# A change to a kernel

A Trainium2 kernel in raw Bass. Each change is traced through the code before it is run; then its result is given, and at the end why.

## The inputs

From the reference program:

~~~python
D_MODEL = 1024
BATCH = 1
SEQ = 128
DEPTH = 2
DEC_BATCH = 1
DEC_SEQ = 512
PAST_LEN = 128
GRID_W = 64
HEAD_DIM = 64
A_HEADS = 8
A_KV_HEADS = 2
B_HEADS = 8
NA_ROWS = 8
NA_COLS = 16
Q_BLOCK = 128
ROPE_THETA = 10000.0
D_INNER = 2 * D_MODEL
SSD_HEAD_DIM = 64
SSD_HEADS = D_INNER // SSD_HEAD_DIM
SSD_GROUPS = 4
SSD_STATE = 128
SSD_CONV = 5
SSD_CHUNK = 128
D_FF = 2816
N_MOD = 9
N_ATTN_LAYERS = (DEPTH + 1) // 2
N_SSD_LAYERS = DEPTH // 2
EPS = 1e-6
A_Q = A_HEADS * HEAD_DIM
A_KV = A_KV_HEADS * HEAD_DIM
B_W = B_HEADS * HEAD_DIM
ATTN_IN = A_Q + 2 * A_KV + 3 * B_W
ATTN_OUT = A_Q + B_W
SSD_BC = SSD_GROUPS * SSD_STATE
SSD_CONV_DIM = D_INNER + 2 * SSD_BC
SSD_IN = D_INNER + SSD_CONV_DIM + 2 * SSD_HEADS
kernel_name = "hybrid_flow_gqa_natten_ssd_macaron"
~~~

The reference program's inputs, by name, type and shape:

~~~text
x_prompt: float32 [1, 128, 1024]
x_sample: float32 [1, 512, 1024]
cache_attn_k: float32 [1, 1, 128, 2, 64]
cache_attn_v: float32 [1, 1, 128, 2, 64]
cache_na_k: float32 [1, 1, 128, 8, 64]
cache_na_v: float32 [1, 1, 128, 8, 64]
state_ssd_fwd: float32 [1, 1, 32, 64, 128]
state_ssd_bwd: float32 [1, 1, 32, 64, 128]
c: float32 [1, 1024]
c_ctx: float32 [1024]
w_mod: float32 [2, 1024, 9216]
b_mod: float32 [2, 9216]
norm_pre: float32 [2, 3, 1024]
norm_post: float32 [2, 3, 1024]
ffn_w_gate: float32 [2, 2, 1024, 2816]
ffn_w_up: float32 [2, 2, 1024, 2816]
ffn_w_down: float32 [2, 2, 2816, 1024]
attn_w_in: float32 [1, 1024, 2304]
attn_w_out: float32 [1, 1024, 1024]
attn_q_norm: float32 [1, 64]
attn_k_norm: float32 [1, 64]
na_rpb: float32 [1, 8, 15, 31]
ssd_w_in: float32 [1, 1024, 5184]
ssd_conv_w: float32 [1, 5, 3072]
ssd_conv_b: float32 [1, 3072]
ssd_dt_bias: float32 [1, 64]
ssd_a_log: float32 [1, 2, 32]
ssd_d: float32 [1, 32]
ssd_norm: float32 [1, 2048]
ssd_w_out: float32 [1, 2048, 1024]
~~~

## The kernel

This version passes the check below. Parts that the changes do not touch are left out, as marked.

~~~python
import concourse.bass as bass
from concourse import mybir
from contextlib import ExitStack
import numpy as np
F32 = mybir.dt.float32
F32R = mybir.dt.float32r
ACT = mybir.ActivationFunctionType
ALU = mybir.AluOpType
AXX = mybir.AxisListType.X
D = 1024
KD = D // 128
CTX, LAT = 128, 512
T = CTX + LAT
C = T // 2
# ... lines 15 to 19 left out
NMOD = 9
MT = NMOD * KD
HEADS = 8
HD = 64
BLK = T // 128
ZT, XT, BCT = 16, 16, 8
FIRST_MODS = 16
# ... lines 27 to 53 left out
    units = []
# ... lines 55 to 67 left out
    at, freed, tenant, events = 0, {"dve": 0, "act": 0}, {}, 0
# ... lines 69 to 75 left out
        u.before = [tenant[b] for b in u.banks if b in tenant]
# ... lines 77 to 91 left out
class Steps:
    def __init__(self, eng, sem):
        self.eng, self.sem, self.n = eng, sem, 0
# ... lines 95 to 97 left out
    def wait(self):
        self.eng.wait_ge(self.sem, self.n)
# ... lines 100 to 113 left out
def attention_jobs():
# ... lines 115 to 117 left out
    jobs = [Job(i, *k) for i, k in enumerate(kinds)]
    n, tenant = 0, {}
    for job in jobs:
        job.g0 = n
        job.before = []
        for q in range(len(job.groups)):
            job.before.append(tenant.get(q))
# ... lines 125 to 128 left out
def build(nc, d, subs):
    phases = [p for s in subs for p in phases_of(s)]
    units = units_of(phases)
# ... lines 132 to 137 left out
    mod_at, t = {}, FIRST_MODS
    for u in units:
        if not u.place[0] and u.p.name in ("guA", "guB", "dnA"):
            mod_at[u.u] = list(range(t, min(2 * MT, t + (2 if u.p.name == "dnA" and u.p.s == 0 else 1))))
# ... lines 142 to 145 left out
    with ctx:
        def sb(name, shape, dt=F32):
            return ctx.enter_context(nc.sbuf_tensor(name, shape, dt))
        def sem(name):
            return ctx.enter_context(nc.semaphore(name))
# ... lines 151 to 157 left out
        nbuf = sb("nbuf", [128, 6 * C])
        dg = sb("dg", [128, 2, C])
        mod = sb("mod", [128, 2 * MT, 2])
        bmod = sb("bmod", [128, 2 * MT, 2])
        npre = sb("npre", [128, 6, KD, 2])
        npost = sb("npost", [128, 6, KD, 2])
        ga = sb("ga", [128, KD, 2])
# ... lines 165 to 169 left out
        mraw = sb("mraw", [128, 2, D])
        A0 = (nc.sbuf_base + 31) // 32 * 32
        area = sb("area", [128, (AREA + 32) // 4])
        def at(name, shape, off, dt=F32):
            return nc.alloc_sbuf_tensor_at(name, shape, dt, offset=A0 + off)
# ... lines 175 to 180 left out
        first_products = at("first_products", [128, D], 81920)
        sc = (at("sc0", [128, D], 2 * HB), at("sc1", [128, D], 89600))
        cst = sb("cst", [128, 3 * 128])
        gqk = sb("gqk", [128, 2])
        ident, hones, rotm = cst[:, 0:128], cst[:, 128:256], cst[:, 256:384]
# ... lines 186 to 193 left out
        sqb = at("sqb", [128, 2, T], 76288)
        rsb = at("rsb", [128, 2, T], 81408)
        ptr = (at("ptr", [128, 2 * T], 86528), nbuf[:, 0:2 * T])
        turned = at("turned", [128, LAT], 86528)
# ... lines 198 to 203 stand in the diff
        cv = at("cv", [128, 2, T + 4], 66624)
        yh = at("yh", [128, KD, T], 40960, F32R)
        yl = at("yl", [128, KD, T], 0, F32R)
        dtt = at("dtt", [128, BLK, 64], 83968)
# ... lines 208 to 216 left out
        mflat = mraw[:, :, :].rearrange("p a b -> p (a b)")
        tri = mflat[:, 1280:1792].rearrange("p (k l) -> p k l", k=4)
        neg, ex, up = at("neg", [128, T], 71776), at("ex", [128, T], 74336), at("up", [128, T], 76896)
        sp_max, sp_ln = nbuf[:, T:2 * T], nbuf[:, 2 * T:3 * T]
# ... lines 221 to 223 left out
        cols_d = nbuf[:, T:3 * T].rearrange("p (j r) -> p j r", j=BLK)
        hi_rows = nbuf[:, 0:T]
# ... lines 226 to 231 left out
        em = mraw
# ... lines 233 to 236 left out
        xtok = nbuf[:, 0:1024].rearrange("p (b c) -> p b c", b=2)
        ssq = nbuf[:, 1024:1024 + T]
# ... lines 239 to 242 left out
        sf = at_m("sf", [128, 2048], 0)
        sbw = at_m("sbw", [128, 4, 2048], 8192)
        ey = sb("ey", [128, 2, 3])
        st = sb("st", [128, 4, 4, 2])
        P = ctx.enter_context(nc.psum_tensor("P", [128, 8, 512], F32))
# ... lines 248 to 253 stand in the diff
        freed = {"dve": sem("freed_dve"), "act": sem("freed_act")}
        mod_mac = sem("mod_mac")
        consts = sem("consts")
        sc_in = sem("sc_in")
        silu_c = sem("silu_c")
        own = sem("own")
# ... lines 260 to 268 left out
        rb_ready = [sem("rb_ready0"), sem("rb_ready1")]
# ... lines 270 to 273 left out
        fac_ready = sem("fac_ready")
# ... lines 275 to 344 left out
        y_evac = sem("y_evac")
        y_done = sem("y_done")
        y_high = sem("y_high")
        y_split = sem("y_split")
# ... lines 349 to 354 stand in the diff
            return P[:, u.banks[0]:u.banks[0] + 2, 0:C] if len(u.hs) == 2 else P[:, u.banks[0], 0:C]
        def tokens(ap, u):
            return two(ap) if len(u.hs) == 2 else half(ap, u.hs[0])
        def half(ap, h):
# ... lines 359 to 381 left out
        PRE, POST = 0, 1
# ... lines 383 to 390 left out
        ADDED = {PRE: (2, 4, 6), POST: (1, 2, 3, 4, 5, 6)}
        DIRECT = {PRE: (1, 3, 5, 7), POST: (7,)}
# ... lines 393 to 396 left out
        def sq_slot(h, k):
            i = 3 * h + (1 + k % 2 if k else 0)
            return nbuf[:, C * i:C * i + C]
        SIDES = (((0, 0, CTX), (1, CTX, C)), ((1, C, T),))
        SHIFT = {s: MT * (s // 3) + 3 * KD * (s % 3) for s in range(6)}
        UPDATE = {0: {1: (0, 1), 2: (2, 3)}, 1: {1: (0,), 2: (1,), 3: (2,), 4: (3,)}}
# ... lines 403 to 408 stand in the diff
        PRE_SPREAD = {0: (4, 4), 1: (6, 5)}
        @block.sync
        def _(sp):
            def load_conditions():
# ... lines 413 to 432 stand in the diff
                                 (vc[:, :], d["vc"]), (trig[:, :, :], d["trig"])):
# ... lines 434 to 440 stand in the diff
                sp.wait_ge(unit_done, p.u0)
                sp.dma_start(sbw[:, 3, :], d["s0"][1]).then_inc(st_in, 16)
                sp.dma_start(sf[:, :], d["s0"][0]).then_inc(st_in, 16)
                sp.wait_ge(lo_done, p.u0 + 2)
                for b in range(4):
                    sp.wait_ge(z_out[b], 16 * len(z_units[b::4]))
                for i, (j, g) in enumerate(ITEMS):
                    if i >= 2:
                        sp.wait_ge(y_done, i - 1)
                    sp.dma_start(zin[:, i % 2, :, :], d["zspill"][4 * g:4 * g + 4][:, :, chunk(j)].rearrange("f p t -> p f t")).then_inc(z_back[i % 2], 16)
                    if 1 <= i <= GROUPS:
                        for w in range(2):
                            k = 2 * (i - 1) + w
                            sp.wait_ge(s_done, len(PREPASS) + k + 1)
                            sp.dma_start(d["s_ctx"][w][:, 512 * (i - 1):512 * i], so[:, k % 4, :]).then_inc(st_out[k % 4], 16)
                sp.wait_ge(y_done, len(ITEMS))
            mods_due = sorted(mod_at)
            for u in units:
                p = u.p
                if p.name == "aout" and u.u == p.u0 + 6:
                    sp.wait_ge(unit_done, p.u0 + 1)
# ... lines 462 to 468 stand in the diff
                    ssd_inputs(p)
                for v in mods_due:
                    if v + 2 == u.u:
                        for t in mod_at[v]:
                            load_mod(t)
            sp.wait_ge(x_ready[0], KD * (last_sub + 1))
            sp.dma_start(d["y"][:, :, 0:C], x[:, :, 0:C]).then_inc(out_sem, 16)
            sp.wait_ge(x_ready[1], KD * (last_sub + 1))
            sp.dma_start(d["y"][:, :, C:T], x[:, :, C:T]).then_inc(out_sem, 16)
            for b in range(4):
                sp.wait_ge(st_out[b], 32)
            sp.wait_ge(kv_out, 32)
            sp.wait_ge(out_sem, 32)
        @block.gpsimd
        def _(pool):
            G = nc.gpsimd
            def add_square(kind, s, h, k):
# ... lines 486 to 489 left out
                G.tensor_tensor(sq_slot(h, 0), sq_slot(h, 0), sq_slot(h, k), ALU.add).then_inc(ssq_add[h], 1)
# ... lines 491 to 500 left out
            def both(i, hf):
                pool.wait_ge(e_done, 4 * i + 2 * hf + 2)
                m = em[:, i % 2, 512 * hf:512 * hf + 512]
                G.tensor_tensor(m, m, eb, ALU.add).then_inc(em_add, 1)
            def offs(i):
                pool.wait_ge(offm_done, i - GROUPS + 1)
                G.tensor_tensor(toff[:, i % 2, 0:512], toff[:, i % 2, 0:512], toff[:, i % 2, 512:1024], ALU.add).then_inc(off_sum, 1)
            def squares(i):
                j, g = ITEMS[i]
                pool.wait_ge(g_sq, i + 1)
                own_pool(G.tensor_tensor(sq4[:, 0:256], sq4[:, 0:256], sq4[:, 256:512], ALU.add))
                own_pool.wait()
                if g == 0:
                    G.tensor_tensor(ssq[:, chunk(j)], sq4[:, 0:128], sq4[:, 128:256], ALU.add).then_inc(g_add, 1)
                else:
                    own_pool(G.tensor_tensor(sq4[:, 0:128], sq4[:, 0:128], sq4[:, 128:256], ALU.add))
                    own_pool.wait()
                    pool.wait_ge(g_add, i)
                    G.tensor_tensor(ssq[:, chunk(j)], ssq[:, chunk(j)], sq4[:, 0:128], ALU.add).then_inc(g_add, 1)
# ... lines 520 to 536 left out
            def window(s, place, s_next):
                where, i = place
                if where == "L0" and 2 <= i:
                    add_square(POST, s, 0, i - 1)
                if where == "L1" and 2 <= i:
                    add_square(POST, s, 1, i - 1)
                if where == "L1" and s_next is not None:
                    for k in SQUARES[0].get(i, ()):
                        if k in ADDED[PRE]:
                            add_square(PRE, s_next, 0, k)
            for h in range(2):
                for k in ADDED[PRE]:
                    add_square(PRE, 0, h, k)
            for u in units:
# ... lines 551 to 553 left out
                if u.place[0] == "F0" and s:
                    for k in SQUARES[1].get(u.place[1], ()):
                        if k in ADDED[PRE]:
                            add_square(PRE, s, 1, k)
# ... lines 558 to 560 left out
        def _(act):
            def high(u):
                act.wait_ge(arrived[u.u % 2], 16 * (u.u // 2 + 1))
                if u.u >= SPLITS:
                    act.wait_ge(unit_done, u.u - SPLITS + 1)
                n = u.p.nk * 128
                nc.scalar.copy(wh[:, u.u % SPLITS, 0:n], raw[:, u.u % 2, 0:n]).then_inc(hi_done, 1)
            def square(kind, s, h, k):
# ... lines 569 to 576 left out
                elif k - 2 in DIRECT[kind]:
                    act.wait_ge(sq_sum[h], direct_before(kind, s) + DIRECT[kind].index(k - 2) + 1)
                src = x if kind == PRE else ft
                nc.scalar.square(sq_slot(h, k), half(src[:, k, :], h)).then_inc(sq_done[h], 1)
            def post_factor(s, k):
                act.wait_ge(fac_ready, 2 * s + 2)
# ... lines 583 to 586 left out
            def root(kind, s, h):
                if kind == POST and s == 4:
                    act.wait_ge(g_var[h], 1)
                    nc.scalar.activation(r3[:, h, 0, :], r3[:, h, 1, :], ACT.Sqrt).then_inc(rt_done[h], 1)
                    return
                act.wait_ge(tot_done[h], norm_no(kind, s) + 1)
                act.wait_ge(consts, 1)
                nc.scalar.activation(r3[:, h, 0, :], norm_total(kind, s, h), ACT.Sqrt, bias=eps[:, 0:1], scale=1.0 / D).then_inc(rt_done[h], 1)
            def shifted(s, h, k):
                act.wait_ge(t_done[h], KD * s + k + 1)
                for c, t0, t1 in SIDES[h]:
                    ins = nc.scalar.activation(xh[:, k, t0:t1], ft[:, k, t0:t1], ACT.Identity, bias=mod[:, SHIFT[s] + k, c:c + 1])
                ins.then_inc(xh_done[h], 1)
# ... lines 600 to 633 left out
            def head_root(k):
# ... lines 635 to 638 left out
                nc.scalar.activation(two(r), P[:, 6:8, 0:C], ACT.Ln, bias=eps[:, 0:1], scale=1.0 / HD).then_inc(hq_log, 1)
                act.wait_ge(hq_log, k + 1)
                nc.scalar.activation(r, r, ACT.Exp, scale=-0.5).then_inc(hq_root, 1)
# ... lines 642 to 650 left out
            def exps(job):
# ... lines 652 to 655 left out
                for h in range(2):
                    nc.scalar.activation(pb[:, i % 2, h, 0:job.n], score(job)[:, h, :], ACT.Exp, bias=st[:, 1, q, h:h + 1],
                                         scale=1.0 if job.kind[0] == "n" else HD ** -0.5,
                                         accum_out=st[:, 2, q, h:h + 1]).then_inc(p_done, 1)
            def shares(job):
                i, q = job.i, job.i % 4
                act.wait_ge(rc_done, i - 15)
                for h in range(2):
                    p = pb[:, i % 2, h, 0:job.n]
                    nc.scalar.activation(p, p, ACT.Copy, scale=st[:, 3, q, h:h + 1]).then_inc(pn_done, 1)
            def turn(job):
# ... lines 667 to 669 left out
                for q, group in enumerate(job.groups):
# ... lines 671 to 721 left out
            def scan():
# ... lines 723 to 746 left out
                for i in range(-1, len(ITEMS)):
                    nxt = i + 1
                    if nxt < len(ITEMS):
                        act.wait_ge(x_tr, len(PREPASS) + nxt + 1)
                        if nxt >= 2:
                            act.wait_ge(diag_done, nxt - 1)
                            act.wait_ge(xw_done, max(n for n, x in enumerate(STATES) if n >= len(PREPASS) and x[0:2] <= ITEMS[nxt - 2]) + 1)
# ... lines 754 to 757 left out
                    if nxt < len(ITEMS):
                        exps(nxt, 1)
                        if ITEMS[nxt][1] == 0:
                            tokens_of(ITEMS[nxt][0])
# ... lines 762 to 780 stand in the diff
                    high(units[u.u + 2])
                where, i = u.place
                if p.name == "ain" and not where:
                    prepare(i - AHEAD)
                if where == "L0" and i:
                    post_square(s, 0, units[p.u0 + i - 1], i - 1)
# ... lines 787 to 792 stand in the diff
                if s == 2 and p.name == "guA" and u.u == p.u0 + 2 * AHEAD:
                    act.wait_ge(sc_in, 64)
                    for c in range(2):
                        nc.scalar.activation(sc[c][:, :], sc[c][:, :], ACT.Silu).then_inc(silu_c, 1)
                if p.name in ("guA", "guB") and u.n % 2 == 0:
# ... lines 798 to 800 left out
                    nc.scalar.activation(tokens(sg[:, u.event % 2, :], u), acc(u), ACT.Silu).then_inc(sg_done, 1)
                elif p.name == "sx":
# ... lines 803 to 813 left out
                    nc.scalar.activation(xs[:, n, 0:CTX], cv[:, b, 0:CTX], ACT.Silu)
                    nc.scalar.activation(xs[:, n, CTX:T], cv[:, b, CTX + 4:T + 4], ACT.Silu).then_inc(xs_done, 1)
                elif p.name in ("sz", "szB"):
# ... lines 817 to 824 left out
                    nc.scalar.activation(z, acc(u), ACT.Silu).then_inc(freed["act"], len(u.hs))
                    act.wait_ge(freed["act"], u.freed)
                    nc.scalar.activation(z, z, ACT.Copy, scale=gvec[:, n:n + 1]).then_inc(z_scaled, 1)
# ... lines 828 to 837 left out
            root(POST, last_sub, 1)
        @block.vector
        def _(dve):
# ... lines 841 to 844 left out
            def low(u):
                dve.wait_ge(arrived[u.u % 2], 16 * (u.u // 2 + 1))
                dve.wait_ge(hi_done, u.u + 1)
                n = u.p.nk * 128
                V.tensor_tensor(wl[:, u.u % SPLITS, 0:n], raw[:, u.u % 2, 0:n],
                                wh[:, u.u % SPLITS, 0:n].bitcast(F32), ALU.subtract).then_inc(lo_done, 1)
            def spread(kind, s, h):
                if kind == POST and s == 4:
                    dve.wait_ge(tot_done[h], norm_no(kind, s) + 1)
                    dve.wait_ge(g_eps, 1)
                    V.scalar_tensor_tensor(r3[:, h, 1, :], norm_total(kind, s, h), 1.0 / D, ey[:, h, :], ALU.mult, ALU.add).then_inc(g_var[h], 1)
                dve.wait_ge(rt_done[h], norm_no(kind, s) + 1)
                me(V.reciprocal(r3[:, h, 1, :], r3[:, h, 0, :]))
                me.wait()
                V.tensor_tensor(dg[:, h, 0:256].rearrange("p (b c) -> p b c", b=2), bc_mid(ident, 2), bc_last(r3[:, h, 1, 0:2], 128), ALU.mult)
                V.tensor_scalar(dg[:, h, 256:C], ident[:, 64:128], r3[:, h, 1, 2:3], None, ALU.mult).then_inc(dg_done[h], 1)
            def update(s, h, pair):
                dve.wait_ge(rb_ready[h], norm_no(POST, s) + 1)
                k = 2 * pair
                scale = norm_scale(POST, s, h)
                f2 = ft[:, k:k + 2, C * h:C * h + C]
                if h == 0:
                    dve.wait_ge(fac_done, KD * s + k + 2)
                    me(V.tensor_tensor(f2, f2, bc_mid(scale, 2), ALU.mult))
                else:
                    for j in (k, k + 1):
                        me(V.scalar_tensor_tensor(half(ft[:, j, :], h), half(ft[:, j, :], h), gp[:, j, 1:2], scale,
                                                  ALU.mult, ALU.mult))
                me.wait()
                x2 = x[:, k:k + 2, C * h:C * h + C]
                V.tensor_tensor(x2, x2, f2, ALU.add).then_inc(x_ready[h], 2)
            def normed(s, h, k):
                dve.wait_ge(rb_ready[h], norm_no(PRE, s) + 1)
                for c, t0, t1 in SIDES[h]:
                    ins = V.scalar_tensor_tensor(ft[:, k, t0:t1], x[:, k, t0:t1], ga[:, k, c:c + 1],
                                                 norm_scale(PRE, s, h)[:, t0 - C * h:t1 - C * h], ALU.mult, ALU.mult)
                ins.then_inc(t_done[h], 1)
            def lows(s, h, k):
                dve.wait_ge(xh_done[h], KD * s + k + 1)
                for c, t0, t1 in SIDES[h]:
                    ins = V.scalar_tensor_tensor(xl[:, k, t0:t1], ft[:, k, t0:t1], mod[:, SHIFT[s] + k, c:c + 1],
                                                 xh[:, k, t0:t1].bitcast(F32), ALU.add, ALU.subtract)
                ins.then_inc(xn_ready[h], 1)
            def window0(s, i):
                if i == 0:
                    spread(POST, s, 0)
                for pair in UPDATE[0].get(i, ()):
                    update(s, 0, pair)
                if s < last_sub:
                    if i == PRE_SCALE[0]:
                        spread(PRE, s + 1, 0)
                    for pair in NORMED[0].get(i, ()):
                        normed(s + 1, 0, 2 * pair)
                        normed(s + 1, 0, 2 * pair + 1)
                        if pair:
                            lows(s + 1, 0, 2 * pair - 2)
                            lows(s + 1, 0, 2 * pair - 1)
            def window1(s, i):
                if i == 0:
                    lows(s, 0, KD - 2)
                    lows(s, 0, KD - 1)
                    spread(POST, s - 1, 1)
                for pair in UPDATE[1].get(i, ()):
                    update(s - 1, 1, pair)
                if i == PRE_SCALE[1]:
                    spread(PRE, s, 1)
                for pair in NORMED[1].get(i, ()):
                    normed(s, 1, 2 * pair)
                    normed(s, 1, 2 * pair + 1)
                    if pair:
# ... lines 915 to 925 stand in the diff
            def head_norm(k):
                dve.wait_ge(attn_in, 16 * 4)
                dve.wait_ge(hq_root, k + 1)
                V.scalar_tensor_tensor(pt[:, k, :], pt[:, k, :], gqk[:, k // 4:k // 4 + 1], rsb[:, k % 2, :],
                                       ALU.mult, ALU.mult).then_inc(hq_norm, 1)
            def rope(k):
# ... lines 932 to 935 left out
                me.wait()
                dve.wait_ge(at_free, k + 1)
                V.tensor_tensor(pt[:, k, CTX:T], pt[:, k, CTX:T], turned[:, :], ALU.add).then_inc(roped, 1)
# ... lines 939 to 947 left out
            def front(job):
# ... lines 949 to 951 left out
                if job.kind == "nl":
# ... lines 953 to 955 left out
                    me(V.tensor_tensor(score(job)[:, :, 0:2 * WIN], score(job)[:, :, 0:2 * WIN], table, ALU.add))
                    me.wait()
                me(V.reduce_max(mx, score(job), AXX))
                me.wait()
                V.tensor_scalar(nm, mx, -1.0 if job.kind[0] == "n" else -HD ** -0.5, None, ALU.mult).then_inc(nm_done, 1)
            def shares(job):
# ... lines 962 to 968 left out
                me.wait()
# ... lines 970 to 972 left out
            def take(job):
                i = job.i
                o = P[:, out_bank(job), 0:128]
                if job.kind == "nl":
                    o = o.rearrange("p (c r) -> p r c", r=8)
                    hi, lo = [grid(m[:, job.to, CTX:T])[:, :, 16 * job.b:16 * job.b + 16] for m in (xh, xl)]
                else:
                    hi, lo = [queries(m[:, job.to, :], job) for m in (xh, xl)]
# ... lines 981 to 983 left out
                V.tensor_tensor(lo, o, hi.bitcast(F32), ALU.subtract).then_inc(o_done, 1)
# ... lines 985 to 993 left out
            def decays(m):
                if m == 0:
# ... lines 996 to 1000 left out
                    me.wait()
                    V.tensor_tensor(ng, ng, v, ALU.min).then_inc(sp_dve, 1)
                    dve.wait_ge(sp_act, 1)
                    V.tensor_scalar(u, e, 1.0, None, ALU.add).then_inc(sp_dve, 1)
                    dve.wait_ge(sp_dve, 2)
                    me(V.tensor_scalar(ng, u, -1.0, 1e-30, ALU.add, ALU.max))
                    me.wait()
                    me(V.tensor_scalar(v, ng, 1e-30, None, ALU.is_equal))
                    me(V.reciprocal(ng, ng))
                    me.wait()
                    dve.wait_ge(sp_act, 2)
                    me(V.tensor_tensor(ng, ng, ln, ALU.mult))
                    me.wait()
                    me(V.tensor_tensor(ng, ng, v, ALU.add))
                    me.wait()
                    me(V.tensor_tensor(ng, ng, e, ALU.mult))
                    me.wait()
                    me(V.tensor_tensor(v, ng, mx, ALU.add))
                    me.wait()
                    V.memset(tick[:, 0:1], 0.0).then_inc(sp_dve, 1)
                if m == 2:
                    dve.wait_ge(dt_tr, 1)
                    me(V.tensor_copy(dtt[:, :, :], P[:, 7, 0:320].rearrange("p (j h) -> p j h", j=BLK)))
                    me.wait()
# ... lines 1025 to 1029 left out
                    me.wait()
# ... lines 1031 to 1045 left out
                if m in (5, 6):
# ... lines 1047 to 1050 left out
                    me.wait()
                    me(V.scalar_tensor_tensor(rows, hi, kmask[:, 1:2], rows, ALU.mult, ALU.add))
                    me.wait()
                    me(V.tensor_scalar(lk[:, t, :], rows, kmask[:, 2:3], kmask[:, 3:4], ALU.mult, ALU.add))
                    me.wait()
                    V.tensor_scalar(rows, rows, kmask[:, 3:4], kmask[:, 2:3], ALU.mult, ALU.add).then_inc(rows_done, 1)
            def scan():
                heads = lambda ap: ap.rearrange("p (h q) -> p h q", h=GH)
                def weighted(n, src):
# ... lines 1060 to 1062 left out
                    V.tensor_tensor(heads(xw[:, n % 2, :]), heads(src), bc_last(wdt[:, w, j, GH * g:GH * g + GH], HD),
                                    ALU.mult).then_inc(xw_done, 1)
                def take(n):
# ... lines 1066 to 1075 left out
                    if w == 0:
                        src = dst = sf[:, cols]
                        bank = 7
                    else:
                        src, dst = sbw[:, j - 1, cols], sbw[:, j - 2, cols]
                        bank = 4 if n % 2 else 7
                    dve.wait_ge(s_done, n) if n else None
                    me(V.tensor_tensor(heads(dst), heads(src), decay, ALU.mult))
                    me.wait()
                    V.tensor_tensor(dst, dst, P[:, bank, :], ALU.add).then_inc(s_done, 1)
# ... lines 1086 to 1095 left out
                def products(i, hf):
# ... lines 1097 to 1101 left out
                def take_y(i):
                    j, g = ITEMS[i]
                    dve.wait_ge(diag_done, i + 1)
                    for q in range(4):
                        y = xs[:, 4 * g + q, chunk(j)]
                        ins = V.scalar_tensor_tensor(y, y, dvec[:, 4 * g + q:4 * g + q + 1], P[:, 6, 128 * q:128 * q + 128], ALU.mult, ALU.add)
# ... lines 1108 to 1112 left out
                def takes(i):
                    for n, x in enumerate(STATES):
# ... lines 1115 to 1118 left out
                for i in range(-1, len(ITEMS)):
# ... lines 1120 to 1122 left out
                    if nxt < len(ITEMS):
# ... lines 1124 to 1135 left out
                        products(nxt, 0)
                        for n, x in enumerate(STATES):
# ... lines 1138 to 1140 left out
                        products(nxt, 1)
# ... lines 1142 to 1150 left out
                        dve.wait_ge(y_split, f - KD + 1)
                    V.tensor_tensor(l[:, k, :], xs[:, f, :], h[:, k, :].bitcast(F32), ALU.subtract).then_inc(y_split, 1)
            def gated_floor():
                dve.wait_ge(g_tot, 1)
# ... lines 1155 to 1170 stand in the diff
                m0 = SHIFT[s] + 2 * KD
# ... lines 1172 to 1187 stand in the diff
                if where == "L0" and i == 0:
                    post_factor(s)
                    if s < last_sub:
                        pre_factor(s + 1)
                if where == "L1":
# ... lines 1193 to 1199 stand in the diff
                    low(units[u.u + 2])
                if p.name == "ain" and not where:
                    prepare(i - AHEAD)
                if p.name == "sx" and u.u == p.u0:
                    dve.wait_ge(ssd_in, 64)
                    me(V.memset(pad[:, :, :], 0.0))
                    me.wait()
# ... lines 1207 to 1210 left out
                if p.name in ("guA", "guB"):
                    if n % 2:
# ... lines 1213 to 1216 left out
                        t, hi, lo = tokens(ht[:, :], u), tokens(hh[:, m, :], u), tokens(hl[:, m, :], u)
# ... lines 1218 to 1221 left out
                        V.tensor_tensor(lo, t, hi.bitcast(F32), ALU.subtract).then_inc(h_ready, 1)
# ... lines 1223 to 1236 left out
                elif p.name in ("dnB", "soutB"):
                    V.tensor_tensor(tokens(ft[:, n, :], u), tokens(ft[:, n, :], u), acc(u), ALU.add).then_inc(freed["dve"], len(u.hs))
                elif p.name == "sx":
# ... lines 1240 to 1243 left out
                    for k in range(5):
                        src = pad[:, b, k:k + T + 4]
                        if k == 0:
                            V.tensor_scalar(cv[:, b, :], src, w[:, 0:1], w[:, 5:6], ALU.mult, ALU.add).then_inc(freed["dve"], 2)
                            dve.wait_ge(freed["dve"], u.freed)
                        else:
                            ins = V.scalar_tensor_tensor(cv[:, b, :], src, w[:, k:k + 1], cv[:, b, :], ALU.mult, ALU.add)
# ... lines 1251 to 1260 left out
                elif p.name == "sdt":
                    V.tensor_scalar(two(dtr[:, :]), acc(u), dtb, None, ALU.add).then_inc(freed["dve"], 2)
                if p.name == "soutA" and n == 2:
                    gated_floor()
                for t in mod_at.get(u.u, ()):
                    dve.wait_ge(silu_c, 2 if s < 2 else 4)
                    mod_tile(t)
                if p.name == "ain" and u.u == p.u1 - 1:
                    attention(p)
            spread(POST, last_sub, 1)
            for pair in range(KD // 2):
# ... lines 1272 to 1278 stand in the diff
                    ins = nc.tensor.matmul(norm_total(kind, s, h)[:, b:b + 1], sq_slot(h, k)[:, c0:c0 + 128], ones[:, 0:1],
                                           start=start and b == 0, stop=stop and b == 2)
                return ins
            def total(kind, s, h, k):
                first = k == DIRECT[kind][0]
# ... lines 1284 to 1291 left out
            def spread(kind, s, h):
                scale = norm_scale(kind, s, h)
                pe.wait_ge(dg_done[h], norm_no(kind, s) + 1)
                nc.tensor.matmul(scale, ones[:, :], dg[:, h, :], start=True, stop=True).then_inc(rb_ready[h], 1)
            def window0(s, place):
                if place == POST_TOTAL[0]:
                    total(POST, s, 0, KD - 1)
                if place == POST_SPREAD[0]:
                    spread(POST, s, 0)
                if s < last_sub:
                    if place in PRE_DIRECT[0]:
                        total(PRE, s + 1, 0, PRE_DIRECT[0][place])
                    if place == PRE_SPREAD[0]:
                        spread(PRE, s + 1, 0)
            def window1(s, place):
                if place == POST_TOTAL[1]:
                    total(POST, s - 1, 1, KD - 1)
                if place == POST_SPREAD[1]:
                    spread(POST, s - 1, 1)
                if place in PRE_DIRECT[1]:
                    total(PRE, s, 1, PRE_DIRECT[1][place])
                if place == PRE_SPREAD[1]:
                    spread(PRE, s, 1)
            def unit(u):
                p, s = u.p, u.p.s
                rh, rl = {"dnA": (hh, hl), "dnB": (hh, hl), "soutB": (yh, yl)}.get(p.name, (xh, xl))
# ... lines 1318 to 1320 left out
                for k in range(p.nk):
# ... lines 1322 to 1332 left out
                    for tenth in range(10):
                        if min(p.nk - 1, tenth * p.nk // 10) == k:
# ... lines 1335 to 1344 left out
                            if u.place[0] == "F0" and s:
                                window1(s, (u.place[1], tenth))
                    for w, m in ((wh, rh), (wh, rl), (wl, rh)):
                        for i, h in enumerate(u.hs):
# ... lines 1349 to 1353 left out
            def scores_of(job):
# ... lines 1355 to 1362 left out
                if job.kind in ("gc", "nc"):
                    for h, rows in enumerate(halves):
                        ins = nc.tensor.matmul(score(job)[:, h, :], queries(pt[rows, job.tq, :], job), pt[rows, job.tk, 0:CTX], start=True, stop=True)
                else:
                    n = LAT if job.kind == "gl" else 2 * WIN
                    for h, rows in enumerate(halves):
# ... lines 1369 to 1452 left out
            mm = nc.tensor.matmul
            def decays(place, s):
# ... lines 1455 to 1460 left out
                if place == (3, 0):
# ... lines 1462 to 1465 left out
                    mm(P[:, 7, 0:320], ones[:, :], da[:, :, :].rearrange("p j h -> p (j h)"), start=True, stop=True).then_inc(dec_sum, 1)
# ... lines 1467 to 1486 left out
            def scan(last):
# ... lines 1488 to 1498 left out
                def state(n, bank):
                    j, g, w = STATES[n]
                    pe.wait_ge(xw_done, n + 1)
                    mm(P[:, bank, :], btok[:, 128 * g:128 * g + 128], xw[:, n % 2, :], start=True, stop=True).then_inc(s_sum, 1)
# ... lines 1503 to 1517 left out
                def products(j):
                    if j:
                        pe.wait_ge(m_done, 2 * GROUPS * j)
                    for g in range(GROUPS):
                        ins = mm(P[:, 3, 128 * g:128 * g + 128], xs[:, XT + g, chunk(j)], xs[:, XT + 4 + g, chunk(j)], start=True, stop=True)
                    ins.then_inc(cb_done, 1)
                def segments(i, hf):
# ... lines 1525 to 1529 left out
                    for w in range(2):
                        r = 64 * (g % 2) + 32 * w
                        mm(P[:, w, :], lk[r:r + 32, t, chunk(j)], rk[t][r:r + 32, 512 * hf:512 * hf + 512], start=True, stop=False)
                    for w in range(2):
                        ins = mm(P[:, w, :].rearrange("p (h l) -> p h l", h=4), identr, bc_mid(tmaskr[:, w, :], 4),
                                 start=False, stop=True)
                    ins.then_inc(seg_done, 1)
                def states_of(i):
                    j, g = ITEMS[i]
                    for n, x in enumerate(STATES):
# ... lines 1540 to 1543 left out
                for i in range(-1, len(ITEMS)):
# ... lines 1545 to 1547 left out
                    if nxt < len(ITEMS):
# ... lines 1549 to 1554 left out
                        if g == 0:
                            products(j)
                        segments(nxt, 0)
                        if j:
# ... lines 1559 to 1565 left out
                            for w in range(2):
                                ins = mm(P[:, 4 + w, :], xs[:, XT + 4 + g, chunk(j)], (sf if w == 0 else sbw[:, j - 1, :])[:, 512 * g:512 * g + 512],
# ... lines 1568 to 1570 left out
                    if i >= 0:
# ... lines 1572 to 1580 left out
                        for q in range(4):
                            pair = [(P[64 * v:64 * v + 64, 6, 128 * q:128 * q + 128], 2 * q + v) for v in range(2)]
                            for out, h in pair:
                                ins = mm(out, xtok[:, i % 2, 64 * h:64 * h + 64], em[:, i % 2, 128 * h:128 * h + 128], start=True, stop=(j == 0))
                            if j:
                                for out, h in pair:
                                    ins = mm(out, toff[:, i % 2, 64 * h:64 * h + 64], ident, start=False, stop=True)
# ... lines 1588 to 1590 left out
                        pe.wait_ge(s_done, len(PREPASS) + sum(1 for x in STATES[len(PREPASS):] if x[0] < j))
                        turn_b(j, 7)
            def gated_totals():
                pe.wait_ge(g_add, len(ITEMS))
                for h in range(2):
# ... lines 1596 to 1607 stand in the diff
                if u.p.name == "sx" and u.u == u.p.u1 - 1:
                    scan(u)
            total(POST, last_sub, 1, KD - 1)
            spread(POST, last_sub, 1)
def constants():
    i = np.arange(128)
    rot = np.zeros((128, 128), np.float32)
# ... lines 1615 to 1618 left out
    return np.concatenate([np.eye(128), (i[:, None] // 64 == i[None] // 64), rot], 1).astype(np.float32)
def rotary_tables():
    t = np.arange(LAT, dtype=np.int32)
    inv = (1.0 / (np.float32(10000.0) ** (np.arange(16, dtype=np.float32) / np.float32(16)))).astype(np.float32)
    f = np.arange(128)
    pos = np.where((f[:, None] % 64) < 32, t[None] // 64, t[None] % 64).astype(np.float32)
    ang = (pos * inv[f % 16][:, None]).astype(np.float32)
    return np.stack([np.cos(ang), np.sin(ang)], 1).astype(np.float32)
def neighbourhood_tables(rpb):
    r, c = np.arange(8), np.arange(16)
    out = np.full((HEADS, 16, 8, 3, 32, 8), NEG, np.float32)
    for w, (q0, k0) in enumerate(((0, 0), (16, 8), (48, 32))):
        first = np.clip(q0 + c - 8, 0, 48)
# ... lines 1632 to 1637 left out
def kernel(**inp):
# ... lines 1639 to 1643 left out
    def put(name, a):
        a = np.ascontiguousarray(a)
        arrays[name + "_d"] = a
        d[name] = nc.dram_tensor(name + "_d", a.shape, F32, kind="ExternalInput").ap()
    I = {k: np.asarray(v) for k, v in inp.items()}
    def feat(a):
        return a.T.reshape(-1, 128, a.shape[0]).transpose(1, 0, 2)
    def units(w):
# ... lines 1652 to 1657 stand in the diff
    put("npre", two(I["norm_pre"].reshape(6, KD, 128).transpose(2, 0, 1)))
    put("npost", two(I["norm_post"].reshape(6, KD, 128).transpose(2, 0, 1)))
    put("wmod", I["w_mod"].transpose(0, 2, 1).reshape(2 * MT, 128, D))
    gu = [np.stack([units(I["ffn_w_gate"][l, f]), units(I["ffn_w_up"][l, f])], 1).reshape(2 * FFT, 128, D)
          for l in range(2) for f in range(2)]
    put("wgu", np.concatenate(gu))
    KA = HALF[0] * 128
    put("wdA", np.concatenate([units(I["ffn_w_down"][l, f][:KA]) for l in range(2) for f in range(2)]))
    put("wdB", np.concatenate([units(I["ffn_w_down"][l, f][KA:]) for l in range(2) for f in range(2)]))
    a_in, a_out = I["attn_w_in"][0], I["attn_w_out"][0]
    pair = lambda a: a.reshape(2, 4, HD, -1).transpose(1, 0, 2, 3).reshape(8 * HD, -1)
    put("ain", units(np.concatenate([pair(a_in[:, :512].T).T, a_in[:, 512:]], 1)))
    put("aout", units(np.concatenate([pair(a_out[:512]), a_out[512:]])))
    put("gqk", np.stack([np.tile(I["attn_q_norm"][0], 2), np.tile(I["attn_k_norm"][0], 2)], 1))
    put("kc", np.concatenate([I["cache_attn_k"].reshape(128, 128), I["cache_na_k"].reshape(128, 512)], 1).T.reshape(5, 128, 128).transpose(1, 0, 2))
    put("vc", np.concatenate([I["cache_attn_v"].reshape(128, 128), I["cache_na_v"].reshape(128, 512)], 1))
    put("cst", constants())
    put("trig", rotary_tables())
    put("bias", neighbourhood_tables(I["na_rpb"][0]))
    s_in, s_out, di = I["ssd_w_in"][0], I["ssd_w_out"][0], 128 * ZT
    cdim = 128 * (XT + BCT)
    put("sz", units(s_in[:, :di]))
    put("sx", units(s_in[:, di:di + cdim]))
    put("sdt", units(np.pad(s_in[:, di + cdim:], ((0, 0), (0, 64)))))
    put("soutA", units(s_out[:D]))
    put("soutB", units(s_out[D:]))
    conv = np.concatenate([I["ssd_conv_w"][0], I["ssd_conv_b"]])
    put("cw", conv.reshape(6, XT + BCT, 128).transpose(2, 1, 0))
    per_tile = lambda a: a.reshape(XT, 128).T
    put("svec", np.concatenate([per_tile(np.repeat(I["ssd_d"][0], HD)), per_tile(I["ssd_norm"][0]),
                                np.tile(I["ssd_a_log"][0].reshape(1, 64), (128, 1)),
                                np.pad(I["ssd_dt_bias"][0], (0, 64))[:, None]], 1))
    put("s0", np.stack([I[n].reshape(2048, 128).T for n in ("state_ssd_fwd", "state_ssd_bwd")]))
    i = np.arange(128)
    a, b = i[:, None], i[None]
    put("tri", np.stack([a <= b, a >= b, a > b, a < b], 1).astype(np.float32))
    kind = i // 8 % 4
    marks = np.stack([kind % 2, 1 - 2 * (kind % 2), kind // 2, 1 - kind // 2], 1)
    put("scst", np.concatenate([np.where(a <= b, 0, NEG), np.where(a >= b, 0, NEG), i[:, None] % 8 == np.arange(8)[None], marks], 1).astype(np.float32))
# ... lines 1697 to 1702 left out
    y = r["y_d"].transpose(1, 0, 2).reshape(D, T).T
# ... lines 1704 to 1709 left out
~~~

## The check

Each version is built for the chip and then run in the instruction-level simulator with its race detector on. The run must end, and the outputs must be finite and agree with the reference within bounds. A version can fail by a data race, a semaphore race, a deadlock, NaN or inf, wrong values, a read of memory that it has not written, or a refusal by the build. The simulator fills memory that was never written with NaN and refuses most reads of bytes that still belong to an earlier tile. The race detector takes semaphore waits and drains, with what follows from them, as order. Queue order serves between TensorE's matmuls and transposes, except in the row-tile case below; on another engine it does not order a compute instruction's write after an earlier compute instruction's read, whatever the distance. It also counts as data races, when nothing orders them, two engines on one PSUM bank and 32-partition quadrant, reads included; two matmuls from different row tiles of one tiling mode into one bank and quadrant; and two Pool instructions in which different Q7 cores both read or both write the same 16 partitions, the cores being counted from each operand's start partition. A wait on an engine's compute instruction covers its earlier compute instructions. Most reads of SBUF or PSUM bytes last written under another tensor's name are refused, padding included.

## Change 1, to the kernel above

~~~diff
--- before.py
+++ after.py
@@ -198,6 +198,9 @@
         tb = (mraw[:, :, :].rearrange("p a b -> p (a b)")[:, 0:6 * 256], at("tb", [128, 6 * 256], 35840))
         def at_m(name, shape, off, dt=F32):
             return nc.alloc_sbuf_tensor_at(name, shape, dt, offset=M0 + off)
+        wshift = at("wshift", [128, KD, D], 0)
+        wscale = at_m("wscale", [128, KD, D], 0)
+        condf = at("condf", [128, KD, 2], 60416)
         xs = at("xs", [128, XT + BCT, T], 0)
         zb = at("zb", [128, 4, T], 51200)
         pad = at("pad", [128, 2, T + 8], 61440)
@@ -248,6 +251,12 @@
         arrived = [sem("arrived0"), sem("arrived1")]
         marrived = [sem("marrived0"), sem("marrived1")]
         in_sem = sem("in_sem")
+        x_in = sem("x_in")
+        condf_in = sem("condf_in")
+        condf_done = sem("condf_done")
+        shift_in = [sem("shift_in%d" % t) for t in range(KD)]
+        scale_in = [sem("scale_in%d" % t) for t in range(KD)]
+        scale_sum = sem("scale_sum")
         hi_done = sem("hi_done")
         lo_done = sem("lo_done")
         unit_done = sem("unit_done")
@@ -349,6 +358,8 @@
         pool_own = sem("pool_own")
         out_sem = sem("out_sem")
         block = ctx.enter_context(nc.Block())
+        def made(t):
+            return 2 * (t if t <= KD else t - KD)
         def two(ap):
             return ap.rearrange("p (b c) -> p b c", b=2)
         def acc(u):
@@ -403,6 +414,7 @@
         SQUARES = {0: {2: (0, 1, 2, 3), 3: (4, 5, 6, 7)}, 1: {2: (0, 1), 3: (2, 3), 4: (4, 5), 5: (6, 7)}}
         PRE_SCALE = {0: 4, 1: 6}
         NORMED = {0: {4: (0,), 5: (1,), 6: (2,), 7: (3,)}, 1: {6: (0,), 7: (1,), 8: (2,), 9: (3,)}}
+        FIRST_NORMED = {2: (0,), 3: (1,), 4: (2,), 5: (3,)}
         POST_TOTAL = {0: (0, 4), 1: (0, 5)}
         POST_SPREAD = {0: (1, 0), 1: (1, 2)}
         PRE_DIRECT = {0: {(2, 9): 1, (3, 0): 3, (3, 6): 5, (3, 9): 7}, 1: {(3, 4): 1, (4, 4): 3, (5, 4): 5, (6, 0): 7}}
@@ -413,20 +425,33 @@
                 for c in range(2):
                     sp.dma_start(sc[c][:, :], d["cond"][c]).then_inc(sc_in, 16)
             def load_mod(t):
-                if t >= 2:
-                    sp.wait_ge(mod_mac, 2 * (t - 1))
+                if t >= FIRST_MODS + 2:
+                    sp.wait_ge(mod_mac, made(t - 1))
                 sp.dma_start(mraw[:, t % 2, :], d["wmod"][t]).then_inc(marrived[t % 2], 16)
-            load_conditions()
-            for t in range(FIRST_MODS):
-                if t == 2:
-                    for dst, src in ((bmod[:, :, :], d["bmod"]), (npre[:, :, :, :], d["npre"]),
-                                     (npost[:, :, :, :], d["npost"]), (cst[:, :], d["cst"]), (x[:, :, :], d["x"])):
-                        sp.dma_start(dst, src).then_inc(in_sem, 16)
-                load_mod(t)
             def load_unit(u):
                 if u.u >= 2:
                     sp.wait_ge(lo_done, u.u - 1)
                 sp.dma_start(raw[:, u.u % 2, 0:u.p.nk * 128], d[u.p.w][u.p.w0 + u.n]).then_inc(arrived[u.u % 2], 16)
+            def load_shift(t):
+                sp.dma_start(wshift[:, t, :], d["wmod"][t]).then_inc(shift_in[t], 16)
+            def load_scale(t):
+                sp.dma_start(wscale[:, t, :], d["wscale"][t]).then_inc(scale_in[t], 16)
+            sp.dma_start(condf[:, :, :], d["condf"]).then_inc(condf_in, 16)
+            load_conditions()
+            load_shift(0)
+            load_scale(0)
+            load_shift(1)
+            for dst, src in ((bmod[:, :, :], d["bmod"]), (npre[:, :, :, :], d["npre"]),
+                             (npost[:, :, :, :], d["npost"]), (cst[:, :], d["cst"])):
+                sp.dma_start(dst, src).then_inc(in_sem, 16)
+            sp.dma_start(x[:, :, :], d["x"]).then_inc(x_in, 16)
+            for t in range(1, KD):
+                load_scale(t)
+                if t + 1 < KD:
+                    load_shift(t + 1)
+                if t == KD - 3:
+                    load_unit(units[0])
+            load_unit(units[1])
             def attention_inputs(p):
                 sp.wait_ge(unit_done, p.u0)
                 for dst, src in ((gqk[:, :], d["gqk"]), (kc[:, :, :], d["kc"]),
@@ -434,7 +459,7 @@
                     sp.dma_start(dst, src).then_inc(attn_in, 16)
             def ssd_inputs(p):
                 sp.wait_ge(unit_done, p.u0)
-                sp.wait_ge(mod_mac, 4 * MT)
+                sp.wait_ge(mod_mac, made(2 * MT))
                 for dst, src in ((tri[:, :, :], d["tri"]), (cw[:, :, :], d["cw"]), (svec[:, :], d["svec"]), (scst[:, :], d["scst"])):
                     sp.dma_start(dst, src).then_inc(ssd_in, 16)
             def ssd_states(p):
@@ -462,7 +487,8 @@
                     load_conditions()
                 if p.name == "soutA" and u.u == p.u0 + 2:
                     ssd_states(p)
-                load_unit(u)
+                if u.u >= 2:
+                    load_unit(u)
                 if p.name == "ain" and u.u == p.u0 + 8:
                     attention_inputs(p)
                 if p.name == "sz" and u.u == p.u0 + 2:
@@ -762,19 +788,22 @@
                 square_y(len(ITEMS) - 1)
                 for f in range(ZT):
                     nc.scalar.copy((xh if f < KD else yh)[:, f % KD, :], xs[:, f, :]).then_inc(y_high, 1)
+            act.wait_ge(condf_in, 16)
+            nc.scalar.activation(condf[:, :, :], condf[:, :, :], ACT.Silu).then_inc(condf_done, 1)
             act.wait_ge(sc_in, 32)
             for c in range(2):
                 nc.scalar.activation(sc[c][:, :], sc[c][:, :], ACT.Silu).then_inc(silu_c, 1)
-            act.wait_ge(in_sem, 16 * 5)
+            act.wait_ge(x_in, 16)
             for h in range(2):
                 for k in range(KD):
                     square(PRE, 0, h, k)
-                root(PRE, 0, h)
+            root(PRE, 0, 0)
             high(units[0])
-            high(units[1])
-            for h in range(2):
-                for k in range(KD):
-                    shifted(0, h, k)
+            for k in range(KD):
+                if k == KD // 2:
+                    high(units[1])
+                shifted(0, 0, k)
+            root(PRE, 0, 1)
             for u in units:
                 p, s = u.p, u.p.s
                 if u.u + 2 < len(units):
@@ -787,6 +816,10 @@
                     post_factor(s, i - 1)
                 if where == "L1":
                     window0(s, i, (p.name, s))
+                if where == "F0" and not s:
+                    for pair in FIRST_NORMED.get(i, ()):
+                        for k in (2 * pair, 2 * pair + 1):
+                            shifted(0, 1, k)
                 if where == "F0" and s:
                     last = phases_of(s - 1)[-1].name
                     window1(s, i, (last, s - 1))
@@ -915,11 +948,14 @@
                         lows(s, 1, 2 * pair - 2)
                         lows(s, 1, 2 * pair - 1)
             def mod_tile(t):
-                dve.wait_ge(marrived[t % 2], 16 * (t // 2 + 1))
+                if t < KD:
+                    dve.wait_ge(shift_in[t], 16)
+                else:
+                    dve.wait_ge(marrived[t % 2], 16 * ((t - FIRST_MODS) // 2 + 1))
                 if t:
-                    dve.wait_ge(mod_mac, 2 * t)
-                w = mraw[:, t % 2, :]
-                products = first_products[:, :] if t < FIRST_MODS else nbuf[:, 0:D]
+                    dve.wait_ge(mod_mac, made(t))
+                w = wshift[:, t, :] if t < KD else mraw[:, t % 2, :]
+                products = first_products[:, :] if t < KD else nbuf[:, 0:D]
                 for c in range(2):
                     V.scalar_tensor_tensor(products if c == 0 else w, w, 1.0, sc[c][:, :], ALU.mult, ALU.mult,
                                            accum_out=mod[:, t, c:c + 1]).then_inc(mod_mac, 1)
@@ -1155,16 +1191,25 @@
                 V.tensor_scalar(ey[:, :, :], P[:, 7, 0:6].rearrange("p (h b) -> p h b", h=2), EPS / (128 * ZT), EPS * EPS,
                                 ALU.mult, ALU.add).then_inc(g_eps, 1)
             dve.wait_ge(silu_c, 2)
-            for t in range(FIRST_MODS):
+            for t in range(KD):
                 mod_tile(t)
-            dve.wait_ge(in_sem, 16 * 5)
+                if t == KD - 2:
+                    dve.wait_ge(in_sem, 16 * 4)
+                    spread(PRE, 0, 0)
+            dve.wait_ge(x_in, 16)
             def with_bias(lo, n):
-                dve.wait_ge(mod_mac, 2 * (lo + n))
+                dve.wait_ge(mod_mac, made(lo + n))
                 me(V.tensor_tensor(mod[:, lo:lo + n, :], mod[:, lo:lo + n, :], bmod[:, lo:lo + n, :], ALU.add))
                 me.wait()
             def pre_factor(s):
                 m0 = SHIFT[s]
-                with_bias(m0, 2 * KD)
+                if s:
+                    with_bias(m0, 2 * KD)
+                else:
+                    with_bias(0, KD)
+                    dve.wait_ge(scale_sum, 1)
+                    me(V.tensor_tensor(mod[:, KD:2 * KD, :], P[:, 5, 0:2 * KD].rearrange("p (t c) -> p t c", c=2), bmod[:, KD:2 * KD, :], ALU.add))
+                    me.wait()
                 V.scalar_tensor_tensor(ga[:, :, :], mod[:, m0 + KD:m0 + 2 * KD, :], 1.0, npre[:, s, :, :],
                                        ALU.add, ALU.mult).then_inc(fac_ready, 1)
             def post_factor(s):
@@ -1172,16 +1217,16 @@
                 with_bias(m0, KD)
                 V.scalar_tensor_tensor(gp[:, :, :], mod[:, m0:m0 + KD, :], 1.0 if s % 3 == 1 else 0.5, npost[:, s, :, :],
                                        ALU.mult, ALU.mult).then_inc(fac_ready, 1)
+            low(units[0])
             pre_factor(0)
-            low(units[0])
-            low(units[1])
-            for h in range(2):
-                spread(PRE, 0, h)
-                for k in range(KD):
-                    normed(0, h, k)
-                    if k:
-                        lows(0, h, k - 1)
-                lows(0, h, KD - 1)
+            for k in range(KD):
+                normed(0, 0, k)
+                if k:
+                    lows(0, 0, k - 1)
+                if k == KD - 2:
+                    low(units[1])
+            lows(0, 0, KD - 1)
+            spread(PRE, 0, 1)
             for u in units:
                 p, s, n = u.p, u.p.s, u.n
                 where, i = u.place
@@ -1193,7 +1238,14 @@
                     window0(s, i)
                 if where == "F0" and s:
                     window1(s, i)
-                if where == "F1" and i == 0 and s:
+                if where == "F0" and not s:
+                    for pair in FIRST_NORMED.get(i, ()):
+                        normed(0, 1, 2 * pair)
+                        normed(0, 1, 2 * pair + 1)
+                        if pair:
+                            lows(0, 1, 2 * pair - 2)
+                            lows(0, 1, 2 * pair - 1)
+                if where == "F1" and i == 0:
                     lows(s, 1, KD - 2)
                     lows(s, 1, KD - 1)
                 if u.u + 2 < len(units):
@@ -1272,7 +1324,6 @@
                 update(last_sub, 1, pair)
         @block.tensor
         def _(pe):
-            pe.wait_ge(in_sem, 16 * 5)
             pe.wait_ge(consts, 1)
             def sq_total(kind, s, h, k, start, stop):
                 for b, c0 in enumerate((0, 128, 192)):
@@ -1596,12 +1647,25 @@
                     for b, c0 in enumerate((0, 128, 192)):
                         ins = mm(P[:, 7, 3 * h + b:3 * h + b + 1], ssq[:, C * h + c0:C * h + c0 + 128], ones[:, 0:1], start=True, stop=True)
                 ins.then_inc(g_tot, 1)
+            def scale(t):
+                pe.wait_ge(scale_in[t], 16)
+                for k in range(KD):
+                    ins = mm(P[:, 5, 2 * t:2 * t + 2], wscale[:, t, 128 * k:128 * k + 128], condf[:, k, :],
+                             start=(t == 0 and k == 0), stop=(t == KD - 1 and k == KD - 1))
+                if t == KD - 1:
+                    ins.then_inc(scale_sum, 1)
+            pe.wait_ge(condf_done, 1)
+            scale(0)
             for h in range(2):
-                for k in DIRECT[PRE]:
+                for n, k in enumerate(DIRECT[PRE]):
                     total(PRE, 0, h, k)
-            for h in range(2):
-                spread(PRE, 0, h)
+                    if n < 3:
+                        scale(1 + 3 * h + n)
+            spread(PRE, 0, 0)
+            scale(KD - 1)
             for u in units:
+                if u.u == 2:
+                    spread(PRE, 0, 1)
                 unit(u)
                 if u.p.name == "ain" and u.u == u.p.u1 - 1:
                     attention(u.p)
@@ -1652,6 +1716,8 @@
         K, N = w.shape
         return w.reshape(K // 128, 128, N // 128, 128).transpose(2, 1, 0, 3).reshape(N // 128, 128, K)
     put("x", feat(np.concatenate([I["x_prompt"][0], I["x_sample"][0]])))
+    put("condf", feat(np.stack([I["c_ctx"], I["c"][0]])))
+    put("wscale", units(I["w_mod"][0][:, D:2 * D]))
     put("cond", np.repeat(np.stack([I["c_ctx"], I["c"][0]])[:, None], 128, 1))
     two = lambda a: np.repeat(a[..., None], 2, axis=-1)
     put("bmod", two(I["b_mod"].reshape(2 * MT, 128).T))
~~~

### Trace

1. Hunks in order.
- 198: `wshift` at area bytes 0..32768, `wscale` at M0+0 (32768 bytes), `condf` at 60416 (64 bytes).
- 248: twenty new semaphores.
- 349: `made(t)`. 403: `FIRST_NORMED`.
- 413/434/462: new load order; `x` on `x_in`; `made` in waits; units 0 and 1 loaded early.
- 762/787: Act silus `condf`, delays half 1, and shifts it during F0.
- 915: `mod_tile` reads `wshift` for t<8.
- 1155/1172/1193: DVE makes eight tiles, takes the scales from P bank 5, defers half 1.
- 1272/1596: PE drops the `in_sem` wait, adds `scale(t)`, moves the spreads.
- 1652: host arrays `condf` and `wscale`.

2. Host layout. Does `scale(t)` compute the right product? `units(w)` gives [n, p, k·128+m] = w[128k+p, 128n+m]. `feat` of a [2,1024] stack gives [p,k,c]. The matmul has lhsT `wscale[:, t, 128k:128k+128]` and rhs `condf[:, k, :]`, so it sums w[128k+p, D+128t+m]·silu(c)[128k+p] into P[m,5,2t+c]. That is mod tile 8+t, matching `wmod` rows 1024+128t+m. Both operands are fp32 in SBUF and the output is fp32 in PSUM: legal. The values agree.

3. Bank 5 flags. `start` holds only at t=0,k=0. M=128 touches all four quadrants, so that matmul clears the whole bank's bits. For t=1, k=0 finds columns 2..3 clear and overwrites, setting bits; k=1..7 add. t=7 fills columns 14..15. The Trainium skill's PSUM page states exactly this idiom for groups in disjoint columns. Does a total interleave in bank 5 and clear it? The definition of `norm_total` is left out. `head_root` uses banks 6:8 and the gated totals bank 7, but that does not prove the norm bank; nothing printed points to bank 5.

4. Which scales run? `scale(0)`; then h=0, n=0..2 gives 1,2,3; h=1 gives 4,5,6; n=3 skips; after the spread, 7. All eight, and the last increments `scale_sum` to 1.

5. Bank 5 readers. DVE reads `P[:, 5, 0:16]` after `dve.wait_ge(scale_sum, 1)`. Can PE write bank 5 for a unit during that read? Unit 0 consumes xl produced by `lows(0,0,k)`, which sits after `pre_factor(0)` on DVE. Its `xn_ready` increment covers the earlier read. One PSUM input with `bmod` from SBUF is legal. Ordered.

6. `wscale` bytes. M0 is left out. `sf` plus `sbw` span 40960 bytes there, so 32768 fit. These bytes suit two of xh, xl, ft (20480 each). First writers of those: `normed` writes ft on DVE after `scale_sum`; `shifted` writes xh after `t_done`; `lows` follows. All lie behind the last scale matmul, so none overwrites a weight still being read. Later reads of xh half 0 follow full writes of that half under its own name.

7. `wshift` and `condf` bytes. With two HB buffers at 0 and `sc0` at 2·HB: eleven tiles of 2560 bytes give HB=28160, so `sc0` is 56320..60416 and `condf` starts where it ends. `first_products` is 81920..86016 and `sc1` 89600..93696: disjoint. The hidden-layer buffers overwrite `wshift` only in unit processing, after `with_bias(0, KD)` waited for `made(8)`=16. `condf` is written by DMA, rewritten by Act after `condf_in` 16, and read by PE after `condf_done`.

8. `mod_tile` counts. Tile 0: `shift_in[0]` 16. Tile 7: mod_mac ≥ 14. Tile 16: `made(16)`=16, and `marrived[0]` ≥ 16·(0//2+1)=16, its first load. Tile 17 uses `marrived[1]` 16; tile 18 `marrived[0]` 32. Load 18 waits `made(17)`=18, which is tile 16 done, same slot. End: `made(144)`=272 = 2·(8+128). `with_bias(16, 8)` needs 32 = 2·16 tiles. `with_bias(72,16)` needs 160 = 2·80. No call passes 9..15. A use of mod_mac in a left-out line cannot be checked.

The pair in `mod_tile` where c=1 writes `w` in place after c=0 read it keeps its exact form with the buffer swapped. If queue order failed it, the mraw form, which passes the check, would already have been flagged; the new buffer adds no further access between the two.

9. Removed waits on `in_sem`. DVE uses `ident` in `spread(PRE,0,0)` after waiting 64 at t=6; four DMAs give 64. `npre` and `bmod` are used later on the same engine. PE's later use of `cst` follows `dg_done[0]`, behind that wait. `x` is awaited by Act and by DVE before `normed`. Each new weight tile has its own semaphore, so partial counts cannot mix.

10. Start-up cycle? Act: condf, sc, sixteen squares, `root(PRE,0,0)`. The squares need PE totals. PE needs `condf_done`, `scale_in` and `sq_done` only, before `spread(PRE,0,0)`. DVE at t=6 waits `rt_done[0]`, which Act reaches. PE then spreads and runs `scale(7)`; `pre_factor(0)` proceeds. Nothing waits in a circle.

11. Half 0 by hand. DVE normed 0; normed 1, lows 0; ... normed 4, lows 3 needs xh_done 4, which Act gives with shifted 0..3. Act then does `high(units[1])`, needing only its DMA, and shifted 4. DVE k=6: normed 6, lows 5, `low(units[1])` needs hi_done 2, already passed by Act. Then lows 7, and `spread(PRE,0,1)` needs `root(PRE,0,1)`, which Act issues after shifted 7. Progress holds.

12. Half 1 in F0. PE spreads half 1 before unit 2; dg_done[1] comes before DVE's unit loop, so PE can pass. At i=2 normed 0,1; i=3 normed 2,3 and lows 0,1; i=5 normed 6,7 and lows 4,5; F1 i=0 lows 6,7. The `s` guard there was dropped, so the eight complete. Act shifts pairs at the same i after `high(units[u+2])`, which can wait at most on the current unit or earlier; PE's F0 units do not need half 1, the arrangement s>0 uses with lows finishing at F1 i=0. No cycle.

13. Bank clashes of the delayed root. Could `root(PRE,0,1)` read total 1 while PE writes scale 0 or DVE reads it? The old code had no wait between those either: DVE's spread of half 0 needed only `rt_done[0]`. In that passing code a shared bank would have been a race the detector counts, so the halves lie in different banks. For s>0 this root runs beside F0 units, so units likely avoid those banks.

14. Weighing. No fault was found. Riskiest new access: `wscale` laid over operand buffers, closed by `dve.wait_ge(scale_sum, 1)` before any `normed`. Residual doubt lies in left-out counts and the semaphore total, about twenty more. The forecast is that the version passes.

Verdict before the run: it passes the check (chance of passing: 85 in 100).

### Result

The version failed with a data race.

~~~text
RaceCondition: Single-core race (core 0)
READ(ga) without proper synchronization with prior op WRITE(ga) which is DVE instruction #25, but this READ is only synchronized with DVE instructions through #24.
Prior Instruction I-5862 : DVE TensorScalarPtr wait:S[own]>=3 out=[dt.float32@ga_set:[[16, 128], [1, 16]]] in=[dt.float32@mod_set+16:[[288, 128], [1, 16]], 1, dt.float32@npre_set:[[96, 128], [1, 16]]] op0=AluOpType.add reverse0=False op1=AluOpType.mult reverse1=False apply_transpose=False is_tensor_scalar_addr=False is_scalar_tensor_tensor=True is_tensor_tensor_scan=False negate_second_output=False  update:S[fac_ready]++1
Current Instruction I-5864 : DVE TensorScalarPtr wait:S[rb_ready0]>=1 out=[dt.float32@ft_51_set:[[5120, 128], [1, 128]]] in=[dt.float32@x_set:[[5120, 128], [1, 128]], dt.float32@ga_set:[[16, 128], [1, 1]], dt.float32@P_set+3584:[[4096, 128], [1, 128]]] op0=AluOpType.mult reverse0=False op1=AluOpType.mult reverse1=False apply_transpose=False is_tensor_scalar_addr=False is_scalar_tensor_tensor=True is_tensor_tensor_scan=False negate_second_output=False 
~~~

## Trying a fix

The message says the first `normed(0, 0, 0)` reads `ga` on DVE while ordered only through DVE instruction #24; the write of `ga` is #25, the last instruction of `pre_factor(0)`. That read waits only for `rb_ready0` >= 1. PE posts it after `dg_done[0]`, which DVE's `spread(PRE, 0, 0)` raises. Before the change this spread followed `pre_factor(0)`, so the chain covered the write. The change moved it into the tile loop at `t == KD - 2`, ahead of `pre_factor(0)`; the last `me.wait()`, `own` >= 3, covers only the scale sum. DVE queue order is not completion. The repair must make DVE wait for the write itself, whose increment is `fac_ready` 1. A wait before the half 0 loop keeps the early spread. Half 1 is safe: `spread(PRE, 0, 1)` still follows `pre_factor(0)`.

~~~diff
--- before.py
+++ after.py
@@ -1220,4 +1220,5 @@
             low(units[0])
             pre_factor(0)
+            dve.wait_ge(fac_ready, 1)
             for k in range(KD):
                 normed(0, 0, k)
~~~

The wait for `fac_ready` 1 names the very increment attached to the write of `ga`, so every later `normed` is ordered after it. DVE issued that write just before, and the write needs nothing later, so no deadlock arises. No count changes, and `post_factor(0)` raises `fac_ready` to 2 only later. The remaining risk is a second fault hidden behind this one: the delayed half 1, the new bank 5 reader, or a left-out wait that relied on the old order. Chance of passing: 82 in 100.

The patched version passed the check.

The run confirms that waiting for `fac_ready` 1 cures the race on `ga`; the patched version was not run on a chip. The wait adds no excess order for the first read and gives up no part of the change. Two wordings need correction. The `own` >= 3 wait does not cover "only the scale sum" but earlier DVE work too. Nor must DVE wait "for the write itself": a wait on a later DVE instruction also covers it.

## Why change 1 failed

The deciding rule comes from the check: semaphore waits and drains, with what follows from them, make order, and among compute instructions queue order is granted only between TensorE's matmuls and transposes, except in the row-tile case. Before the change, the `me.wait()` inside the first `spread` also stood between the writer and its reader.

A chip is exposed too. The Trainium skill's VectorE page says that DRAIN does not make a same-engine read-after-write safe, and reports stale per-partition scalars read by the next operation. This exact pair was not run on a chip.

The trace in hindsight. Step 14's "No fault was found" was wrong. Step 11 is true as far as it goes but stops short: "DVE normed 0; normed 1, lows 0" follows progress across engines but never asks what orders `normed` after earlier writes on DVE itself. Step 9 likewise settled `npre` and `bmod` as "used later on the same engine" and did not follow their product. Step 5 examined `pre_factor(0)` only for bank 5, so no step visited `ga`. Step 10 is also wrong in saying that PE needs `condf_done`, `scale_in` and `sq_done` "only": the printed `pe.wait_ge(consts, 1)` comes first. That slip did not decide the result.

The printed code showed it. Listing the waits that went with the moved `spread` would have exposed the gap.

Step 13 rests on a false premise, that the old code had no wait between `root(PRE, 0, 1)` and the writing of scale 0. There `low(units[0])` stood before DVE's `spread(PRE, 0, 0)` and waited for `hi_done`, which Act incremented after `root(PRE, 0, 1)`. The old pass therefore did not show that the banks differ. The message reports no clash there, and the patched version, which keeps the new order, passed.

To carry over. When a change moves a block that contains a wait, or an increment that a later wait counts, list the earlier accesses which that wait happened to cover. Check that each later access that conflicts with one of them is still ordered after it, by a wait, a drain or what follows from them. Among compute instructions, only between TensorE's matmuls and transposes, except across row tiles of one tiling mode in one bank and quadrant, may queue order serve instead.
